# A change to a kernel

A Trainium2 kernel in raw Bass. Each change is traced through the code before it is run; then its result is given, and at the end why.

## The inputs

From the reference program:

~~~python
D_MODEL = 1024
BATCH = 1
SEQ = 512
DEPTH = 1
GRID_W = 64
CTX_LEN = 256
N_FOURIER_GROUPS = 4
FOURIER_GROUP_W = 128
FOURIER_W = N_FOURIER_GROUPS * FOURIER_GROUP_W
N_HEADS = 8
QK_NOPE = 64
QK_ROPE = 32
HEAD_QK = QK_NOPE + QK_ROPE
V_DIM = 64
Q_LORA = 256
KV_LORA = 128
MLA_W = N_HEADS * V_DIM
N_BRANCH = 2
D_FF = 4 * D_MODEL
D_IN = FOURIER_W + Q_LORA + KV_LORA + QK_ROPE + N_BRANCH * D_MODEL
ROPE_THETA = 10000.0
Q_BLOCK = 128
EPS = 1e-6
D_MIX = D_MODEL
D_CONV = D_MIX // 2
D_MLSTM = D_MIX - D_CONV
N_HEADS_2 = 4
HEAD_DIM = D_MLSTM // N_HEADS_2
CONV_WIDTH = 31
QK_CONV_WIDTH = 4
CHUNK = 128
N_GROUPS = 4
EXPERTS_PER_GROUP = 8
N_EXPERTS = N_GROUPS * EXPERTS_PER_GROUP
TOP_K = 2
D_EXPERT = D_MODEL // 2
MOE_BLOCK = 256
F_BIAS_LO = 3.0
F_BIAS_HI = 6.0
D_IN_2 = 2 * D_CONV + 4 * D_MLSTM + 2 * N_HEADS_2
_drawn_inputs = setup_inputs
def setup_inputs(seed=0):
    out = dict(first_inputs(seed))
    for name, value in second_inputs(seed + 1).items():
        if name != "x":
            out[name + "_2"] = value
    return out
def setup_inputs(seed=0):
    import zlib
    import numpy as np
    out = dict(_drawn_inputs(seed))
    spreads = {}
    factors = {'ctx': 3.928,
     'norm1_g': 4.459,
     'b_gate': 8.0,
     'q_norm_g': 8.0,
     'kv_norm_g': 8.0,
     'q_gain': 8.0,
     'k_gain': 8.0,
     'conv_b_2': 3.221,
     'conv_ln_g_2': 4.904,
     'conv_ln_b_2': 4.77,
     'qk_conv_b_2': 5.825,
     'mlstm_norm_g_2': 3.062,
     'norm_ffn_g_2': 2.908,
     'router_group_b_2': 8.0,
     'router_expert_b_2': 5.622,
     'final_norm_g_2': 2.806}
    for name, (base, spread) in spreads.items():
        noise = np.random.default_rng([zlib.crc32(name.encode()), seed]).standard_normal(out[name].shape)
        drawn = base * np.exp(spread * noise) if base else spread * noise
        out[name] = __import__('jax').numpy.asarray(drawn.astype(out[name].dtype))
    for name, factor in factors.items():
        out[name] = (out[name] * factor).astype(out[name].dtype)
    return out
~~~

## The kernel

This version passes the check below. Parts that the changes do not touch are left out, as marked.

~~~python
from contextlib import ExitStack
import concourse.bass as bass
from concourse import mybir
import numpy as np
F32 = mybir.dt.float32
FR = mybir.dt.float32r
BF = mybir.dt.bfloat16
I32 = mybir.dt.int32
U32 = mybir.dt.uint32
ALU = mybir.AluOpType
ACT = mybir.ActivationFunctionType
AX = mybir.AxisListType
P = 128
T = 512
TC = 256
D = 1024
DK = 8
EPS = 1e-6
NEXP = 32
# ... lines 20 to 24 left out
    rows = T // 64
# ... lines 26 to 29 left out
    ac = col[:, None] * freqs[None, :]
# ... lines 31 to 55 left out
    put("iota", np.tile(np.arange(32), (P, 1)))
    put("rev", np.tile(64 - np.arange(32), (P, 1)))
# ... lines 58 to 76 left out
    at, n = {}, 0
    for name, w in VECTORS:
        at[name] = n
# ... lines 80 to 82 left out
    units, at = [], {}
# ... lines 84 to 89 left out
    def wide(key, w, k0, k1, n0, n1, step=256):
# ... lines 91 to 122 left out
        self.make, self.sems, self.count, self.value, self.real = make, {}, {}, {}, False
# ... lines 124 to 134 left out
        assert self.real or key not in self.value, key
        assert not self.real or self.value[key] == (name, n), (key, name, n)
        self.value[key] = (name, n)
    def also(self, name, key):
        self.name(key, name, self.count[name])
    def done(self, *key):
        if key == (None,):
            return None, 0
        if not self.real:
            return None, 0
        name, n = self.value[key]
        return self.sem(name), n
class Engine:
    def __init__(self, book, name, e):
        self.book, self.name, self.e, self.s, self.seen = book, name, e, name, {}
    def stage(self, name):
        self.s = f"{self.name}_{name}"
    def inc(self, *key, on=None):
        return self.book.up(f"{self.name}_{on}" if on else self.s, 1, (self.name,) + key if key else None)
    def also(self, *key):
        self.book.also(self.s, (self.name,) + key)
    def own(self):
        n = self.book.count.get(self.s, 0)
        return (self.book.sem(self.s), n) if self.book.real and n else (None, 0)
    def land(self, sem, *key):
        return self.book.up("dma_" + sem, 16, ("dma",) + (key or (sem,)))
    def wait_ge(self, sem, value):
        if sem is not None and value > 0 and self.seen.get(id(sem), 0) < value:
            self.e.wait_ge(sem, value)
            self.seen[id(sem)] = value
class Bank:
    def __init__(self, i, t, before):
        self.i, self.t, self.before = i, t, before
# ... lines 168 to 172 left out
        self.at = {}
        self.freed, self.held, self.turn = [(None,)] * len(self.tiles), set(), 0
    def take(self, key, freed, hold=False):
        while self.turn in self.held:
            self.turn = (self.turn + 1) % len(self.tiles)
        i = self.turn
        self.turn = (i + 1) % len(self.tiles)
        assert key not in self.at, key
        b = Bank(i, self.tiles[i], self.freed[i])
        self.freed[i] = freed
        if hold:
            self.held.add(i)
        self.at[key] = b
        return b
# ... lines 187 to 194 left out
def build(nc, A, out, ctx):
    def sb(name, shape, dt=F32):
        return ctx.enter_context(nc.sbuf_tensor(name, shape, dt))
    book = Book(lambda name: ctx.enter_context(nc.semaphore(name)))
    done = book.done
# ... lines 200 to 203 left out
    def at(name, off, shape, dt=F32):
        made[name] = made.get(name, 0) + 1
        t = nc.alloc_sbuf_tensor_at(f"{name}{made[name]}", [P] + list(shape), dt, offset=base0 + 4 * off, align_bytes=4)
        return t[tuple(slice(None) for _ in range(len(shape) + 1))]
    O_HH, O_CST, O_SCR, O_RST, O_RAW, O_HL, PH = 4112, 12352, 13712, 14736, 15248, 21392, 33680
    ccols, cw = layout_constants()
    cst = at("cst", O_CST, [cw])
    def C(name):
        o, w = ccols[name]
        return cst[:, o:o + w]
    ident = C("ident")
# ... lines 215 to 226 left out
    rcol = sb("rcol", [P, 16])
    wifs = sb("wifs", [P, 8, 40], FR)
    wifH, wifL = wifs[:, :, 0:36], wifs[:, :, 4:40]
    z4, mp, dec, nml = sb("z4", [4, 128]), sb("mp", [4, 8]), sb("dec", [4, 4]), sb("nml", [4, 4])
    acol, wcol, dbc, ecol = (sb(n, [P, 4, 4]) for n in ("acol", "wcol", "dbc", "ecol"))
# ... lines 232 to 238 stand in the diff
    nst = sb("nst", [P, 4, 4])
# ... lines 240 to 245 stand in the diff
    hd_ = nc.dram_tensor("h_scratch", [T, D], F32, kind="Internal").ap()
    od = nc.dram_tensor("sum_scratch", [T, D], F32, kind="Internal").ap()
    ps = Banks([ctx.enter_context(nc.psum_tensor(f"ps{i}", [P, 512], F32)) for i in range(8)])
# ... lines 249 to 261 left out
    units = []
    FIRST_RAW = {3: PH + 4096, 4: PH + 12192, 5: PH + 10144, 9: PH + 8192}
    FIRST_HALF = {8: (PH, PH + 2048), 9: (PH + 4096, PH + 15456)}
    def stream(view, k, n, split=True):
        u = Unit()
        u.n, u.view, u.split = len(units), view, split
        w = k * n
        if u.n in FIRST_RAW:
            r = Place(FIRST_RAW[u.n])
        else:
            r = raw_ring.pop(0)
            raw_ring.append(r)
        u.place = r.off
        u.flat = at("raw", r.off, [2048])[:, 0:w]
        u.raw = u.flat.rearrange("p (k n) -> p k n", k=k)
        u.raw_before, r.last = r.last, u
        u.blocks, u.half_keys = None, []
        if split:
            if u.n in FIRST_HALF:
                hi, lo = FIRST_HALF[u.n]
                h = Place(hi)
            else:
                h = half_ring.pop(0)
                half_ring.append(h)
                hi, lo = h.off, h.off + 2048
            u.half_off = hi
            u.hi = at("whi", hi, [w], FR).rearrange("p (k n) -> p k n", k=k)
# ... lines 289 to 294 stand in the diff
    block_user = {}
# ... lines 296 to 335 left out
    STEPS = [(n, None, 4 * c + 3) for c, n in enumerate(U_DN[0])]
    STEP_AT = {n: 4 * c for c, n in enumerate(U_DN[0])}
    for ch in range(1, 4):
        for n in U_UP[ch] + U_DN[ch]:
            STEP_AT[n] = STEPS[-1][2] + 1
# ... lines 341 to 349 stand in the diff
    half_ring.append(Place(PH + 12288))
    U_E["u", 0] = expert_units("u", 0)
# ... lines 352 to 363 stand in the diff
    hcH, hcL = at("hcH", PH + 8192, [8, 256], FR), at("hcL", PH + 10240, [8, 256], FR)
# ... lines 365 to 425 left out
    gdiag, R1 = at("gdiag", PH + 12288, [8, 128]), at("R1", PH + 11264, [8, 128], FR)
# ... lines 427 to 439 left out
    O12, Ot, e8 = tmp("O12", 2, 4, 32), tmp("Ot", 8, 32, dt=FR), tmp("e8", 2, 4, 32)
    Og, Og8 = tmp("Og", 8, 64, dt=FR), e8.rearrange("p k i c -> p (k i) c")
# ... lines 442 to 444 left out
    AS, triB, oneB = tmp("AS", 4, 32, dt=BF), tmp("triB", 128, dt=BF), tmp("oneB", 128, dt=BF)
    p12, q12, b12, u12 = keep[:, 8:16], tmp("q12", 8), tmp("b12", 8), tmp("u12", 8)
    cnt, nov, ob, oi = keep[:, 16:48], tmp("nov", 32), tmp("ob", 32), tmp("oi", 32)
# ... lines 448 to 450 left out
    iot, valt = slots[:, 0:128], slots[:, 128:136]
    R1o = at("R1o", O_HL + 8192, [8, 128], FR)
    assert cursor[0] <= PH + 8192 + 3072, cursor
    NXG = 4
    xg = [at("xg", 1024 * i, [1024]) for i in range(NXG)]
    xH = [at("xH", O_HH + 1024 * i, [8, 128], FR) for i in range(2)]
    xL = [at("xL", O_HH + 2048 + 1024 * i, [8, 128], FR) for i in range(2)]
    aH = [at("aH", O_HH + 4096 + 512 * i, [4, 128], FR) for i in range(2)]
# ... lines 459 to 464 stand in the diff
# ... lines 465 to 467 left out
    so = {n: ctx.enter_context(nc.semaphore("o_" + n)) for n in ("ld", "xg", "pe", "act", "dve", "st", "sl", "tab", "step", "one", "made")}
    def tri(w, x):
# ... lines 470 to 493 left out
    NORMS = {0: (8, 512, oneD, 0), 1: (8, 256, oneD, 1), 2: (2, 512, oneQ, 0), 3: (1, 512, oneK, 0),
             4: (1, 256, oneK, 0), 5: (8, 512, oneD, 0), 6: (8, 512, oneD, 0), 11: (4, 512, one5, 0),
             12: (8, 512, oneD, 0)}
    SPREADS = [0, 1, 2, 3, 4, 5, 6, "h0", 11, "h2"]
    SPREADS2 = ["h1", "h3"]
    HOLD = {U_WO[0]: "prepared", U_F[0]: None, U_CG[1]: None}
    def pe_program(p):
# ... lines 501 to 507 left out
        def mod(j, halves=(0, 1)):
            b = ps.take(("mod", j), ("act", "row", j)) if 0 in halves else ps["mod", j]
            for half in halves:
# ... lines 511 to 515 left out
                for k in range(4):
                    kk = 4 * half + k
# ... lines 518 to 703 left out
        for key, mw, m0 in (("kv", 128, 0), ("kr", 32, 128)):
# ... lines 705 to 1235 left out
        p.wait_ge(*done("dve", "AS"))
        p.wait_ge(*done("pool", "bf"))
        p.wait_ge(*done(*b.before))
        for i in range(4):
            e.matmul(b.t[:, i * 32:(i + 1) * 32], triB, AS[:, i, :], start=True, stop=(i == 0))
# ... lines 1241 to 1247 stand in the diff
            if k == 0:
                fill(b, 7)
            p.wait_ge(*done("dve", "R", k))
            p.wait_ge(*done(*b.before))
            for c in range(8):
                if c == 4 and k == 0:
                    p.wait_ge(*done("dve", "Rb"))
                ins = e.matmul(b.t[:, 0:n], R1[:, c, :], vals[:, c, :], start=(c == 0), stop=(c == 7))
            ins.then_inc(*p.inc("tab", k))
        token_major(3)
        table(0, 32, Ot)
# ... lines 1259 to 1265 stand in the diff
                    fill(b, 12)
                p.wait_ge(*done("dma", "xg", x))
                p.wait_ge(*done(*b.before))
                for d in range(4):
                    ins = e.transpose(b.t[:, d * 128:(d + 1) * 128], xg[x % NXG][:, (4 * q + d) * 128:(4 * q + d + 1) * 128], ident)
                ins.then_inc(*p.inc("x4", x, q))
        def half_mm(x, what, h):
            r = x % 2
            n = U_E[what, x][h]
            u = units[n]
            b = ps.take(("e" + what, x), ("dve", what, x)) if h == 0 else ps["e" + what, x]
            if x == 0 and what == "g" and h == 0:
                fill(b, 3)
            p.wait_ge(*done("dve", "xL", x, h))
            p.wait_ge(*done("dve", "lo", n))
            p.wait_ge(*done(*b.before))
            for k in range(4):
                kk = 4 * h + k
                for i, (l, w) in enumerate(tri((xH[r][:, kk, :], xL[r][:, kk, :]), (u.hi[:, k, :], u.lo[:, k, :]))):
# ... lines 1285 to 1290 stand in the diff
            p.wait_ge(*done(*b.before))
            for d in range(4):
# ... lines 1293 to 1298 stand in the diff
            for h in range(2):
# ... lines 1300 to 1302 left out
                for q in range(2):
                    p.wait_ge(*done(*bs[q].before))
                    for k in range(2):
                        kk = 2 * h + k
                        prs = tri((aH[r][:, kk, :], aL[r][:, kk, :]),
                                  (u.hi[:, k, q * 512:(q + 1) * 512], u.lo[:, k, q * 512:(q + 1) * 512]))
                        for i, (l, w) in enumerate(prs):
                            ins = e.matmul(bs[q].t[:, :], l, w, start=(kk == 0 and i == 0), stop=(kk == 3 and i == 2))
# ... lines 1311 to 1313 left out
        turn_x(0)
# ... lines 1315 to 1336 stand in the diff
        overflow(p, o_pe, (("act", "y", NEXP - 1, 1), ("dve", "aL", NEXP - 1)))
    def act_program(p):
        e = p.e
        ahead, at_ = 2, [0]
        def convert(n):
            u = units[n]
            at_[0] = n + 1
            if not u.split:
                return
            p.wait_ge(*done("dma", "u", n))
            for key in u.half_keys:
                p.wait_ge(*done(*key))
            if HOLD.get(n):
                p.wait_ge(*done("pe", HOLD[n]))
            if n in AFTER:
                for key in AFTER[n]:
                    p.wait_ge(*done(*key))
# ... lines 1354 to 1359 stand in the diff
            use(U_MOD[j][1])
            p.wait_ge(*done("pe", "use", U_MOD[j][1]))
            if j != MODS[0]:
                p.wait_ge(*done("pe", "modT", MODS[MODS.index(j) - 1]))
            e.activation(rowbuf[:, :], ps["mod", j].t[0:4, :], ACT.Copy).then_inc(*p.inc("row", j))
        def square(n, d, src, *before):
            p.wait_ge(*done(*before) if d < 2 else done("pe", "sum", n, d - 2))
            e.activation(scr[:, d % 2, 0:NORMS[n][1]], src, ACT.Square).then_inc(*p.inc("sq", n, d))
        def root(n):
            nd, width, _, place = NORMS[n]
            nt = width // 128
            p.wait_ge(*done("pe", "sum", n, nd - 1))
            e.activation(rcol[:, 4 * place:4 * place + nt], ps["norm", n].t[:, 0:nt], ACT.Sqrt, bias=eps[:, :]).then_inc(
# ... lines 1373 to 1393 left out
        def copy(out_, in_, by):
            e.activation(out_, in_, ACT.Copy).then_inc(*by)
# ... lines 1396 to 1698 left out
        e.activation(t0_, t0_, ACT.Exp, scale=-1.0).then_inc(*p.inc("t0", 1))
# ... lines 1700 to 1712 left out
        e.activation(em, em, ACT.Exp, scale=-1.0).then_inc(*p.inc("em"))
# ... lines 1714 to 1848 left out
        for m in (6, 7):
            p.wait_ge(*done("pe", "gN", m))
            for i in range(4):
                e.activation(hN[:, i, m * 128:(m + 1) * 128], ps["gN", m].t[:, i * 128:(i + 1) * 128], ACT.Copy,
                             scale=rcol[:, i:i + 1]).then_inc(*p.inc("gN", m, i))
# ... lines 1854 to 1860 left out
        def turn_x(x):
            r = x % 2
            for q in range(2):
                p.wait_ge(*done("pe", "x4", x, q))
                if x > 1:
                    p.wait_ge(*done("pe", "use", U_E["u", x - 2][1]))
                else:
                    p.wait_ge(*done("pe", "out2", 7))
                copy(xH[r][:, 4 * q:4 * q + 4, :], ps["x4", x, q].t[:, :].rearrange("p (d c) -> p d c", d=4), p.inc("xH", x, q))
        turn_x(0)
        p.wait_ge(*done("act", "xN", 7))
        for h in range(2):
            e.dma_start(od.rearrange("(i p) d -> p i d", p=P)[:, 2 * h:2 * h + 2, :], xN[:, 2 * h:2 * h + 2, :]).then_inc(
                *p.land("od%d" % h, "od", h))
        p.wait_ge(*done("dve", "ee"))
        e.activation(ee, ee, ACT.Exp).then_inc(*p.inc("ee"))
        e.activation(dd, dd, ACT.Exp).then_inc(*p.inc("dd"))
# ... lines 1878 to 1883 stand in the diff
                p.wait_ge(*done("pe", "a", x - 2))
            e.activation(ac[x % 2], ps["eg", x].t[:, :], ACT.Sigmoid).then_inc(*p.inc("sig", x))
        def turned(x):
            p.wait_ge(*done("pe", "a", x))
            if x > 1:
                p.wait_ge(*done("pe", "use", U_E["d", x - 2][1]))
            copy(aH[x % 2], ps["ea", x].t[:, :].rearrange("p (d c) -> p d c", d=4), p.inc("aH", x))
        def gated(x):
            p.wait_ge(*done("pe", "use", U_E["d", x][1]))
# ... lines 1893 to 1923 stand in the diff
        p.wait_ge(*done("dve", "ovi"))
        overflow(p, o_act, (("pe", "use", U_E["d", NEXP - 1][1]), ("dve", "aL", NEXP - 1)))
        p.stage("final")
        e.activation(warm[:, :], eps[:, :], ACT.Sqrt).then_inc(*p.inc("warm", "f"))
        def rooted(i):
            e.activation(fs[:, 4 + i:5 + i], fs[:, i:i + 1], ACT.Sqrt, bias=eps[:, :], scale=1.0 / 1024).then_inc(
                *p.inc("frt", i))
        for i in range(4):
            p.wait_ge(*done("dma", "ga", i))
# ... lines 1933 to 1935 left out
    def dve_program(p):
        e = p.e
        ahead, at_ = 2, [0]
        def convert(n):
            u = units[n]
            at_[0] = n + 1
            if not u.split:
                return
            p.wait_ge(*done("act", "hi", n))
# ... lines 1945 to 1950 stand in the diff
            use(U_MOD[j][1])
            v = ps["modT", j].t[:, 0:16].rearrange("p (i q c) -> p i q c", i=4, q=2)
            p.wait_ge(*done("pe", "modT", j))
            if j != MODS[0]:
                p.wait_ge(*done("dve", "mod", MODS[MODS.index(j) - 1]))
# ... lines 1956 to 1985 left out
        def spread(s, col_, nt):
            own, dst = (SPREADS2, sqs) if s in SPREADS2 else (SPREADS, rst)
# ... lines 1988 to 1996 left out
        def inverse(n):
            _, width, _, place = NORMS[n]
# ... lines 1999 to 2010 left out
        def normed(n, src, gain, shift, hi, lo, before, d0=0, d1=8):
# ... lines 2012 to 2036 left out
        def copy(out_, in_, by):
            e.tensor_copy(out_, in_).then_inc(*by)
        def TT(out_, a, b, op, *key):
            e.tensor_tensor(out_, a, b, op).then_inc(*p.inc(*key))
        def TS(out_, a, s1, s2, op0, op1=None, key=()):
            if op1 is None:
                e.tensor_scalar(out_, a, s1, None, op0).then_inc(*p.inc(*key))
            else:
                e.tensor_scalar(out_, a, s1, s2, op0, op1).then_inc(*p.inc(*key))
# ... lines 2046 to 2331 left out
        def project(name, ns, scale, before, norm=None, gain=None, shift=None, coming=None, behind=None):
# ... lines 2333 to 2650 left out
        iota = C("iota")
# ... lines 2652 to 2673 left out
        p.wait_ge(*done("dma", "slots"))
        e.scalar_tensor_tensor(out=Ot, in0=valt.unsqueeze(2).broadcast_to([P, 8, 32]), scalar=-4097.0, in1=O8, op0=ALU.add,
                               op1=ALU.mult).then_inc(*p.inc("Ot"))
        p.wait_ge(*done("pe", "pos"))
        pos = ps["pos",].t[:, 0:128].rearrange("p (i c) -> p i c", i=4)
        for k in range(2):
            TT(e8[:, k], pos, O12[:, k], ALU.mult)
        p.wait_ge(*p.own())
        e.tensor_reduce(p12, e8.rearrange("p k i c -> p (k i) c"), AX.X, ALU.add).then_inc(*p.inc())
# ... lines 2683 to 2694 stand in the diff
        for lim in (256.5, 384.5):
            TS(oi, cnt, lim, None, ALU.is_gt)
            p.wait_ge(*p.own())
            TT(nov, nov, oi, ALU.add)
            p.wait_ge(*p.own())
# ... lines 2700 to 2705 stand in the diff
        p.stage("moe")
        ahead = 3
        def turn_x(x):
            r = x % 2
            for q in range(2):
                p.wait_ge(*done("act", "xH", x, q))
                TT(xL[r][:, 4 * q:4 * q + 4, :], ps["x4", x, q].t[:, :].rearrange("p (d c) -> p d c", d=4),
                   xH[r][:, 4 * q:4 * q + 4, :].bitcast(F32), ALU.subtract, "xL", x, q)
        turn_x(0)
        p.wait_ge(*done("act", "dd"))
        e.tensor_reduce(pg, ee, AX.X, ALU.add).then_inc(*p.inc())
# ... lines 2717 to 2723 left out
        p.wait_ge(*p.own())
        TT(Og8, O8, gk.rearrange("p k i -> p (k i)").unsqueeze(2).broadcast_to([P, 8, 32]), ALU.mult)
        p.wait_ge(*p.own())
        copy(Og[:, :, 0:32], Og8, p.inc())
        p.wait_ge(*p.own())
# ... lines 2729 to 2731 left out
        turn_x(1)
        gates_ = ps["tab", 1].t
        p.wait_ge(*done("pe", "tab", 1))
# ... lines 2735 to 2740 stand in the diff
            TT(ac[r], ac[r], ps["eg", x].t[:, :], ALU.mult, "g", x)
            p.wait_ge(*done("dve", "g", x))
            p.wait_ge(*done("pe", "use", U_E["u", x][1]))
            TT(ac[r], ac[r], ps["eu", x].t[:, :], ALU.mult, "u", x)
        def lower_a(x):
# ... lines 2746 to 2772 stand in the diff
        p.stage("final")
        p.wait_ge(*done("dma", "fg"))
# ... lines 2775 to 2781 left out
    def pool_program(p):
# ... lines 2783 to 2854 left out
        for j in range(MIXED, 31):
            if j > MIXED + 1:
                p.wait_ge(*done("pe", "conv", j - 2))
            e.tensor_scalar(diag[j % 2], ident, col("conv_w_2", j * 4 + 3), None, ALU.mult).then_inc(*p.inc("diag", j))
        p.stage("route")
# ... lines 2860 to 2865 stand in the diff
            if x >= NXG:
                p.wait_ge(*done("pe", "x4", x - NXG, 1))
            else:
                p.wait_ge(*done("dve", "idt"))
                p.wait_ge(*done("pe", "xN", 2 * x + 1))
                p.wait_ge(*done("act", "rs", 12))
# ... lines 2872 to 2883 stand in the diff
            if x:
                p.wait_ge(*done("dma", "yb", x - 1))
# ... lines 2886 to 2905 stand in the diff
    def sp_program(p):
        e = p.e
        p.stage("start")
        def load(n):
# ... lines 2910 to 2916 left out
            if n == U_E["g", 1][1]:
                for i in range(4):
                    p.wait_ge(*done("act", "hN", i, 0))
                    e.dma_start(hd_[i * 128:(i + 1) * 128, 0:768], hN[:, i, 0:768]).then_inc(*p.land("hd0", "hd", 0, i))
                p.wait_ge(*done("act", "gN", 7))
                e.dma_start(hd_[:, 768:1024].rearrange("(i p) d -> p i d", p=P), hN[:, :, 768:1024]).then_inc(
# ... lines 2923 to 2929 stand in the diff
                p.wait_ge(*done("pe", "gates"))
            if n == U_OUT[0]:
                p.wait_ge(*done("pe", "modT", 11))
                p.wait_ge(*done("pe", "st", 0, 5))
# ... lines 2934 to 2940 stand in the diff
        for n in (8, 9, 4, 5, 6, 7):
            load(n)
        e.dma_start(ctxT, A["ctx"]).then_inc(*p.land("c"))
# ... lines 2944 to 2950 left out
        for i in range(4):
            p.wait_ge(*done("dve", "res", i))
            e.dma_start(out[0, i * 128:(i + 1) * 128, :], Y[:, i, :]).then_inc(*p.land("out", "out", i))
        p.wait_ge(*done("dma", "out", 3))
        e.nop()
    def brought_back(p):
# ... lines 2957 to 2959 left out
        p.wait_ge(*done("act", "past"))
# ... lines 2961 to 2970 stand in the diff
        e = p.e
        if book.real:
            n = e.value_load(ovi[0:1, 8:9], min_val=0, max_val=NOV)
            def blocks(j):
                with e.If(n > j):
# ... lines 2976 to 2985 stand in the diff
            blocks(0)
        e.nop().then_inc(*p.inc("past"))
    def o_sp(e, j):
        if j:
            e.wait_ge(so["pe"], NPE * j)
        else:
            e.dma_start(slots, A["slots"]).then_inc(so["sl"], 16)
# ... lines 2993 to 2995 left out
        e.dma_start(dst, A["experts"][bass.ds(v, 1)].rearrange("a s p n -> p (a s) n")).then_inc(so["ld"], 16)
    def o_pool(e, j):
# ... lines 2998 to 3002 left out
        e.indirect_dma_start(out=OXG, out_offset=None, in_=hd_[:, :],
                             in_offset=bass.IndirectOffsetOnAxis(ap=idt[:, c:c + 1], axis=0), bounds_check=T - 1,
                             oob_is_err=False).then_inc(so["xg"], 16)
        e.wait_ge(so["act"], NACT * (j + 1))
        e.indirect_dma_start(out=od[:, :], out_offset=bass.IndirectOffsetOnAxis(ap=idt[:, c:c + 1], axis=0), in_=OYB,
                             in_offset=None, bounds_check=T - 1, oob_is_err=False, compute_op=ALU.add).then_inc(so["st"], 16)
# ... lines 3009 to 3065 left out
        rev, j7, iota = C("rev")[:, 0:32], C("j7"), C("iota")
# ... lines 3067 to 3147 left out
    book.count, book.real = {}, True
# ... lines 3149 to 3183 left out
    units, _ = unit_table()
# ... lines 3185 to 3188 left out
    experts = np.zeros((NEXP, 6, P, 2048), np.float32)
# ... lines 3190 to 3225 left out
~~~

## The check

Each version is built for the chip and then run in the instruction-level simulator with its race detector on. The run must end, and the outputs must be finite and agree with the reference within bounds. A version can fail by a data race, a semaphore race, a deadlock, NaN or inf, wrong values, a read of memory that it has not written, or a refusal by the build. The simulator fills memory that was never written with NaN and refuses most reads of bytes that still belong to an earlier tile.

## Change 1, to the kernel above

~~~diff
--- before.py
+++ after.py
@@ -232,7 +232,6 @@
     rb = sb("rb", [P, 36])
     ovi = sb("ovi", [1, 16], I32)
     idt, gsl = sb("idt", [P, NBLK], U32), sb("gsl", [P, NBLK])
-    idh = sb("idh", [P, 4], U32)
     keep = sb("keep", [P, 48])
     fs = sb("fs", [P, 8])
     sqs = sb("sqs", [P, 512])
@@ -240,6 +239,11 @@
     dmax, vsum = sb("dmax", [P, 16]), sb("vsum", [P, 16])
     scr = at("scr", O_SCR, [2, 512])
     rst = at("rst", O_RST, [512])
+    idp, idq = at("idp", O_SCR, [NEXP], U32), at("idq", O_SCR + 32, [NEXP], U32)
+    gsp, gsq = at("gsp", O_SCR + 64, [NEXP]), at("gsq", O_SCR + 96, [NEXP])
+    place, pick, keyr = (at(n, O_SCR + 128 + 32 * i, [NEXP]) for i, n in enumerate(("place", "pick", "keyr")))
+    keyc, halfc, eid = at("keyc", O_SCR + 224, [2]), at("halfc", O_SCR + 226, [1]), at("eid", O_SCR + 232, [NEXP], I32)[0:1]
+    tT, gT = at("tT", O_SCR + 264, [256]), at("gT", O_SCR + 520, [256])
     mod_sum = {j: (sqs, rst)[j % 2] for j in range(4, 12)}
     xT = at("xT", 0, [DK, T])
     hH, hL = at("hH", O_HH, [DK, T], FR), at("hL", O_HH + 4096, [DK, T], FR)
@@ -289,6 +293,7 @@
             u.lo = at("wlo", lo, [w], FR).rearrange("p (k n) -> p k n", k=k)
             u.half_keys = [("pe", "use", h.last.n)] if h.last else []
             h.last = u
+        u.expert = None
         units.append(u)
         return u.n
     BLOCKS = ("a11", "s2", "s1", "s3", "a12", "a22", "s4")
@@ -341,9 +346,19 @@
             STEPS += [(n, j, STEP_AT[n] + j) for j in range(7)] if n in WINOGRAD else [(n, None, STEP_AT[n] + 3)]
     U_QK, U_CG, U_CA, U_V, U_O, U_OUT2 = (order[n] for n in ("qk", "cg", "ca", "v", "o", "out2"))
     MODS = MOD_FIRST
+    def small(x):
+        return x > 2 and x % 2 == 1
+    def expert_unit(what, x, h):
+        k, n = (2, 1024) if what == "d" else (4, 512)
+        i = 2 * "gud".index(what) + h
+        u = stream(A["experts"][x, i] if x < 2 else None, k, n, not small(x))
+        units[u].expert = None if x < 2 else (x, i)
+        return u
     def expert_units(what, x):
-        k, n = (2, 1024) if what == "d" else (4, 512)
-        return [stream(A["experts"][x, 2 * "gud".index(what) + h], k, n) for h in range(2)]
+        return [expert_unit(what, x, h) for h in range(2)]
+    def pair_units(x):
+        made_ = [expert_unit(what, x, h) for h in range(2) for what in "gu"]
+        return made_[0::2], made_[1::2]
     half_ring.insert(0, Place(third.off))
     U_E = {("g", 0): expert_units("g", 0)}
     raw_ring.append(Place(PH + 6144))
@@ -352,12 +367,18 @@
     for x in range(1, NEXP):
         if x == 2:
             raw_ring.append(Place(PH + 8192))
-        U_E["g", x] = expert_units("g", x)
+        if small(x):
+            U_E["g", x], U_E["u", x] = pair_units(x)
+        else:
+            U_E["g", x] = expert_units("g", x)
         if x == 1:
             raw_ring[0:0] = [Place(PH), Place(PH + 2048)]
-        for what in "du" if x + 1 < NEXP else "ud":
-            U_E[what, x - (what == "d")] = expert_units(what, x - (what == "d"))
+        U_E["d", x - 1] = expert_units("d", x - 1)
+        if not small(x):
+            U_E["u", x] = expert_units("u", x)
     U_E["d", NEXP - 1] = expert_units("d", NEXP - 1)
+    split_order = [u.n for u in units if u.split]
+    split_at = [sum(1 for m in split_order if m <= n) - 1 for n in range(len(units))]
     FIFTH = min(u.n for u in units if u.place == PH + 8192 and u.n > U_OUT2[3])
     AFTER = {U_KV: (("dve", "lo", 3),), U_E["g", 0][0]: (("pe", "den", 3), ("pe", "sum", 11, 3)), U_E["g", 1][1]: (("pe", "gN", 7),)}
     ctxT = at("ctxT", PH + 6144, [8, 256])
@@ -459,6 +480,8 @@
     aL = [at("aL", O_HH + 5120 + 512 * i, [4, 128], FR) for i in range(2)]
     ac = [at("ac", O_HH + 6144 + 512 * i, [512]) for i in range(2)]
     yb = [at("yb", o, [1024]) for o in (O_HH + 7168, PH + 4096, PH + 5120)]
+    xS, aS = at("xS", O_HH + 1024, [8, 64]), at("aS", O_HH + 4608, [4, 64])
+    sgS = at("sgS", O_HH + 3072, [4, 64])
     OW = at("OW", O_RAW, [3, 4096])
     OXT, OAT = at("OXT", O_HH, [8, 128]), at("OAT", O_HH + 4096, [4, 128])
     OXG, OAC, OYB = xg[0], ac[0], yb[0]
@@ -1241,7 +1264,9 @@
             for j in range(i):
                 e.matmul(b.t[:, i * 32:(i + 1) * 32], oneB, AS[:, j, :], start=False, stop=(j == i - 1))
         for j in range(4):
-            ins = e.matmul(b.t[:, 128:160], oneB, AS[:, j, :], start=(j == 0), stop=(j == 3))
+            e.matmul(b.t[:, 128:160], oneB, AS[:, j, :], start=(j == 0), stop=(j == 3))
+        for j in range(4):
+            ins = e.matmul(b.t[0:32, 160:161], AS[:, j, :], oneB[:, 0:1], start=(j == 0), stop=(j == 3))
         ins.then_inc(*p.inc("pos"))
         def table(k, n, vals):
             b = ps.take(("tab", k), ("dve", "tab", k))
@@ -1259,7 +1284,70 @@
         for m in range(4, 8):
             token_major(m)
         p.stage("moe")
+        def by_expert():
+            b = ps.take(("byexp",), ("dve", "gT"))
+            p.wait_ge(*done("dve", "R", 1))
+            p.wait_ge(*done(*b.before))
+            for c in range(8):
+                e.matmul(b.t[0:32, 0:128], Ot[:, c, :], R1[:, c, :], start=(c == 0), stop=(c == 7))
+            for c in range(8):
+                ins = e.matmul(b.t[0:64, 128:256], Og[:, c, :], R1[:, c, :], start=(c == 0), stop=(c == 7))
+            ins.then_inc(*p.inc("byexp"))
+        def by_place():
+            b = ps.take(("place",), ("dve", "perm"))
+            p.wait_ge(*done("dve", "pick"))
+            p.wait_ge(*done(*b.before))
+            e.matmul(b.t[0:1, 128:160], valt[0:32, 0:1], pick[0:32, :], start=True, stop=True).then_inc(*p.inc("eid"))
+            p.wait_ge(*done("dve", "gT"))
+            for i, v in enumerate((tT[0:32, 0:128], tT[0:32, 128:256], gT[0:32, 0:128], gT[0:32, 128:256])):
+                ins = e.matmul(b.t[:, 32 * i:32 * i + 32], v, pick[0:32, :], start=True, stop=True)
+            ins.then_inc(*p.inc("place"))
+        def turn_small(x):
+            b = ps.take(("x4", x, 0), ("dve", "xL", x, 0))
+            p.wait_ge(*done("dma", "xg", x))
+            p.wait_ge(*done(*b.before))
+            for d in range(8):
+                ins = e.transpose(b.t[:, d * 64:(d + 1) * 64], xg[x % NXG][0:64, d * 128:(d + 1) * 128], ident[0:64, 0:64])
+            ins.then_inc(*p.inc("x4", x, 0))
+            p.also("x4", x, 1)
+        def pair(x, h):
+            g, u = units[U_E["g", x][h]], units[U_E["u", x][h]]
+            b = ps.take(("gu", x), ("act", "gu", x)) if h == 0 else ps["gu", x]
+            p.wait_ge(*done("dve", "xL", x, 0))
+            p.wait_ge(*done("dma", "u", g.n))
+            p.wait_ge(*done("dma", "u", u.n))
+            p.wait_ge(*done(*b.before))
+            for k in range(4):
+                kk = 4 * h + k
+                e.matmul(b.t[0:64, :], xS[:, kk, :], g.raw[:, k, :], start=(kk == 0), stop=(kk == 7), tile_position=(0, 0))
+                ins = e.matmul(b.t[64:128, :], xS[:, kk, :], u.raw[:, k, :], start=(kk == 0), stop=(kk == 7),
+                               tile_position=(0, 64))
+            ins.then_inc(*p.inc("use", u.n))
+            p.also("use", g.n)
+        def turn_pair(x):
+            b = ps.take(("ea", x), ("dve", "aL", x))
+            p.wait_ge(*done("act", "gu", x))
+            p.wait_ge(*done(*b.before))
+            for d in range(4):
+                ins = e.transpose(b.t[:, d * 128:(d + 1) * 128], ac[1][:, d * 128:(d + 1) * 128], ident)
+            ins.then_inc(*p.inc("a", x))
+        def down_small(x):
+            b = ps.take(("ed", x, 0), ("act", "y", x, 0))
+            p.wait_ge(*done("dve", "aL", x))
+            p.wait_ge(*done(*b.before))
+            for h in range(2):
+                u = units[U_E["d", x][h]]
+                p.wait_ge(*done("dma", "u", u.n))
+                for k in range(2):
+                    kk = 2 * h + k
+                    e.matmul(b.t[0:64, :], aS[:, kk, :], u.raw[:, k, 0:512], start=(kk == 0), stop=(kk == 3),
+                             tile_position=(0, 0))
+                    ins = e.matmul(b.t[64:128, :], aS[:, kk, :], u.raw[:, k, 512:1024], start=(kk == 0), stop=(kk == 3),
+                                   tile_position=(0, 64))
+                ins.then_inc(*p.inc("use", u.n))
         def turn_x(x):
+            if small(x):
+                return turn_small(x)
             for q in range(2):
                 b = ps.take(("x4", x, q), ("dve", "xL", x, q))
                 if x == 0 and q == 0:
@@ -1285,6 +1373,8 @@
                     ins = e.matmul(b.t[:, :], l, w, start=(kk == 0 and i == 0), stop=(kk == 7 and i == 2))
             ins.then_inc(*p.inc("use", n))
         def turn_a(x):
+            if small(x):
+                return turn_pair(x)
             r = x % 2
             b = ps.take(("ea", x), ("dve", "aL", x))
             p.wait_ge(*done("dve", "u", x))
@@ -1293,6 +1383,8 @@
                 ins = e.transpose(b.t[:, d * 128:(d + 1) * 128], ac[r][:, d * 128:(d + 1) * 128], ident)
             ins.then_inc(*p.inc("a", x))
         def down(x, between=None):
+            if small(x):
+                return down_small(x)
             r = x % 2
             bs = [ps.take(("ed", x, q), ("act", "y", x, q)) for q in range(2)]
             p.wait_ge(*done("dve", "aL", x))
@@ -1315,22 +1407,27 @@
         half_mm(0, "g", 0)
         half_mm(0, "g", 1)
         table(1, 64, Og)
+        by_expert()
         turn_x(1)
         for x in range(NEXP):
-            half_mm(x, "u", 0)
-            half_mm(x, "u", 1)
+            if not small(x):
+                half_mm(x, "u", 0)
+                half_mm(x, "u", 1)
+            if x == 0:
+                by_place()
             if x + 1 < NEXP:
-                half_mm(x + 1, "g", 0)
-                turn_a(x)
-                half_mm(x + 1, "g", 1)
+                for h in range(2):
+                    if small(x + 1):
+                        pair(x + 1, h)
+                    else:
+                        half_mm(x + 1, "g", h)
+                    if h == 0:
+                        turn_a(x)
             if x == NEXP - 2:
-                half_mm(x + 1, "u", 0)
-                half_mm(x + 1, "u", 1)
                 down(x, lambda: turn_a(x + 1))
                 down(x + 1)
                 break
-            if x + 2 < NEXP:
-                turn_x(x + 2)
+            turn_x(x + 2)
             down(x)
         p.stage("over")
         p.wait_ge(*done("dve", "ovi"))
@@ -1354,6 +1451,9 @@
             e.activation(u.hi, u.raw, ACT.Copy).then_inc(*p.inc("hi", n, on="hi"))
         def use(n):
             while at_[0] <= min(n + ahead, len(units) - 1) and not (at_[0] in HOLD and at_[0] > n):
+                convert(at_[0])
+        def use_split(n):
+            while split_at[at_[0] - 1] < min(split_at[n] + 3, len(split_order) - 1):
                 convert(at_[0])
         def row(j):
             use(U_MOD[j][0])
@@ -1878,6 +1978,18 @@
         for n in U_E["g", 0]:
             use(n)
         turn_x(1)
+        def paired(x):
+            p.wait_ge(*done("pe", "use", U_E["u", x][1]))
+            p.wait_ge(*done("pe", "a", x - 2))
+            copy(ac[1], ps["gu", x].t[:, :], p.inc("gu", x))
+        def sigmoid_small(x):
+            p.wait_ge(*done("pe", "a", x))
+            if x > 3:
+                p.wait_ge(*done("dve", "aL", x - 2))
+            else:
+                p.wait_ge(*done("pe", "use", U_E["u", 1][1]))
+            e.activation(sgS, ps["ea", x].t[:, :].rearrange("p (d c) -> p d c", d=4)[:, :, 0:64], ACT.Sigmoid).then_inc(
+                *p.inc("sig", x))
         def sigmoid(x):
             p.wait_ge(*done("pe", "use", U_E["g", x][1]))
             if x > 1:
@@ -1893,31 +2005,43 @@
             if x > 2:
                 p.wait_ge(*done("dma", "yb", x - 3))
             p.wait_ge(*done("dve", "tab", 1))
+            if x > 1:
+                p.wait_ge(*done("dve", "perm"))
+            if small(x):
+                e.activation(yb[x % 3][:, 0:512], ps["ed", x, 0].t[:, :], ACT.Copy, scale=gsq[:, x:x + 1]).then_inc(
+                    *p.inc("y", x, 0))
+                p.also("y", x, 1)
+                return
+            g = gsl if x < 2 else gsp
             for q in range(2):
                 e.activation(yb[x % 3][:, q * 512:(q + 1) * 512], ps["ed", x, q].t[:, :], ACT.Copy,
-                             scale=gsl[:, x:x + 1]).then_inc(*p.inc("y", x, q))
+                             scale=g[:, x:x + 1]).then_inc(*p.inc("y", x, q))
         sigmoid(0)
         for x in range(NEXP - 1):
             if x == 8:
-                p.wait_ge(*done("pe", "tab", 1))
+                p.wait_ge(*done("pe", "byexp"))
                 e.dma_start(fgb, A["final_rows"]).then_inc(*p.land("fg"))
-            for n in U_E["u", x]:
-                use(n)
-            if x:
-                use(U_E["g", x + 1][0])
-            turned(x)
-            use(U_E["g", x + 1][0])
-            use(U_E["g", x + 1][1])
-            if x + 2 < NEXP:
-                use(U_E["d", x][0])
+            if small(x):
+                sigmoid_small(x)
+            else:
+                for n in U_E["u", x]:
+                    use_split(n)
+                if x:
+                    use_split(U_E["g", x + 1][0])
+                turned(x)
+            use_split(U_E["g", x + 1][0])
+            use_split(U_E["g", x + 1][1])
+            use_split(U_E["d", x][0])
+            if x + 2 < NEXP and not small(x + 2):
                 turn_x(x + 2)
-                use(U_E["d", x][1])
+            if small(x + 1):
+                paired(x + 1)
+                use_split(U_E["d", x][1])
+                if x == NEXP - 2:
+                    sigmoid_small(x + 1)
+            else:
+                use_split(U_E["d", x][1])
                 sigmoid(x + 1)
-            else:
-                use(U_E["u", x + 1][1])
-                sigmoid(x + 1)
-                use(U_E["d", x][1])
-                turned(x + 1)
             gated(x)
         gated(NEXP - 1)
         p.stage("over")
@@ -1945,6 +2069,9 @@
             e.tensor_tensor(u.lo, u.raw, u.hi.bitcast(F32), ALU.subtract).then_inc(*p.inc("lo", n, on="lo"))
         def use(n):
             while at_[0] <= min(n + ahead, len(units) - 1) and not (at_[0] in HOLD and at_[0] > n):
+                convert(at_[0])
+        def use_split(n):
+            while split_at[at_[0] - 1] < min(split_at[n] + 3, len(split_order) - 1):
                 convert(at_[0])
         def mod(j):
             use(U_MOD[j][0])
@@ -2683,12 +2810,11 @@
         p.wait_ge(*p.own())
         TT(R1[:, 0:4, :], b8(iot, 128)[:, 0:4, :], p12[:, 0:4].unsqueeze(2).broadcast_to([P, 4, 128]), ALU.is_equal, "R", 0)
         TT(R1[:, 4:8, :], b8(iot, 128)[:, 4:8, :], p12[:, 4:8].unsqueeze(2).broadcast_to([P, 4, 128]), ALU.is_equal, "Rb")
+        e.scalar_tensor_tensor(out=keyc[0:32, 0:1], in0=ps["pos",].t[0:32, 160:161], scalar=32.0, in1=valt[0:32, 0:1],
+                               op0=ALU.mult, op1=ALU.subtract).then_inc(*p.inc("keyc"))
         copy(cnt, ps["pos",].t[:, 128:160], p.inc("cnt"))
         p.wait_ge(*done("pe", "tab", 0))
         e.tensor_scalar(idt[:, 0:32], ps["tab", 0].t[:, 0:32], 4096.0, None, ALU.add).then_inc(*p.inc("idt"))
-        for q in range(2):
-            e.tensor_scalar(idh[:, 2 * q:2 * q + 2], ps["tab", 0].t[:, NEXP - 2:NEXP], 4096.0 + 0.5 * q, 2.0, ALU.add,
-                            ALU.mult).then_inc(*p.inc("idh", q))
         p.also("tab", 0)
         p.wait_ge(*p.own())
         TS(nov, cnt, 128.5, None, ALU.is_gt)
@@ -2700,6 +2826,21 @@
         e.tensor_reduce(ovf[:, 0:1], nov, AX.X, ALU.add).then_inc(*p.inc())
         p.wait_ge(*p.own())
         copy(ovi[:, 8:9], ovf[0:1, 0:1], p.inc("ovi"))
+        kc, kr_ = keyc[0:32, 0:1], keyr[0:32, :]
+        e.scalar_tensor_tensor(out=kr_, in0=cnt[0:32, :], scalar=32.0, in1=C("rev")[0:32, 0:32], op0=ALU.mult,
+                               op1=ALU.add).then_inc(*p.inc())
+        e.scalar_tensor_tensor(out=kc, in0=C("tri")[0:32, 2:3], scalar=1.0e6, in1=kc, op0=ALU.mult, op1=ALU.add).then_inc(
+            *p.inc())
+        p.wait_ge(*p.own())
+        TS(kr_[:, 0:2], kr_[:, 0:2], 1.0e6, None, ALU.add)
+        TS(kc, kc, 65.0, None, ALU.add)
+        p.wait_ge(*p.own())
+        TS(kr_, kr_, kc, None, ALU.is_gt)
+        p.wait_ge(*p.own())
+        e.tensor_reduce(keyc[0:32, 1:2], kr_, AX.X, ALU.add).then_inc(*p.inc())
+        p.wait_ge(*p.own())
+        p.wait_ge(*done("pool", "place"))
+        TS(pick[0:32, :], place[0:32, :], keyc[0:32, 1:2], None, ALU.is_equal, key=("pick",))
         convert(U_E["u", 0][0])
         p.stage("moe")
         ahead = 3
@@ -2735,6 +2876,27 @@
         copy(gsl[:, 0:32], gates_[:, 0:32], p.inc())
         p.wait_ge(*p.own())
         TT(gsl[:, 0:32], gsl[:, 0:32], gates_[:, 32:64], ALU.add, "tab", 1)
+        def permute():
+            p.wait_ge(*done("pe", "eid"))
+            TS(eid[:, :], ps["place",].t[0:1, 128:160], -1.0, None, ALU.add, key=("eid",))
+            p.wait_ge(*done("pe", "place"))
+            t = ps["place",].t
+            TS(idp[:, :], t[:, 0:32], 4096.0, None, ALU.add)
+            TS(idq[:, :], t[:, 32:64], halfc[:, 0:1], 2.0, ALU.add, ALU.mult)
+            copy(gsp[:, :], t[:, 64:96], p.inc())
+            copy(gsq[:, :], t[:, 96:128], p.inc("perm"))
+        t = ps["byexp",].t
+        p.wait_ge(*done("pe", "byexp"))
+        p.wait_ge(*done("pe", "use", U_E["g", 0][1]))
+        for o_, w_ in ((0, 128), (128, 64), (192, 64)):
+            copy(tT[0:32, o_:o_ + w_], t[0:32, 0:w_], p.inc())
+        copy(gT[0:32, 128:256], t[32:64, 128:256], p.inc())
+        p.wait_ge(*p.own())
+        TT(gT[0:32, 0:128], gT[0:32, 128:256], t[0:32, 128:256], ALU.add)
+        p.wait_ge(*p.own())
+        for o_ in (128, 192):
+            copy(gT[0:32, o_:o_ + 64], gT[0:32, 0:64], p.inc())
+        p.also("gT")
         def silu(x):
             r = x % 2
             p.wait_ge(*done("act", "sig", x))
@@ -2746,27 +2908,36 @@
             r = x % 2
             p.wait_ge(*done("act", "aH", x))
             TT(aL[r], ps["ea", x].t[:, :].rearrange("p (d c) -> p d c", d=4), aH[r].bitcast(F32), ALU.subtract, "aL", x)
-        for x in range(NEXP - 1):
-            if x:
-                use(U_E["u", x][0])
+        def turn_small(x):
+            p.wait_ge(*done("pe", "x4", x, 0))
+            p.wait_ge(*done("pe", "use", U_E["u", x - 2][1]))
+            copy(xS, ps["x4", x, 0].t[:, :].rearrange("p (d c) -> p d c", d=8), p.inc("xL", x, 0))
+        def silu_small(x):
+            v = ps["ea", x].t[:, :].rearrange("p (d c) -> p d c", d=4)
+            p.wait_ge(*done("act", "sig", x))
+            TT(sgS, sgS, v[:, :, 0:64], ALU.mult, "g", x)
+            p.wait_ge(*done("dve", "g", x))
+            p.wait_ge(*done("pe", "use", U_E["d", x - 2][1]))
+            TT(aS, sgS, v[:, :, 64:128], ALU.mult, "aL", x)
+        for x in range(NEXP):
+            if small(x):
+                silu_small(x)
             else:
-                use(U_E["u", x][0])
-            silu(x)
-            use(U_E["u", x][1])
-            if x:
-                use(U_E["g", x + 1][0])
-            lower_a(x)
-            use(U_E["g", x + 1][0])
-            use(U_E["g", x + 1][1])
-            if x + 2 < NEXP:
-                use(U_E["d", x][0])
-                turn_x(x + 2)
-                use(U_E["d", x][1])
-        use(U_E["u", NEXP - 1][0])
-        silu(NEXP - 1)
-        use(U_E["u", NEXP - 1][1])
-        lower_a(NEXP - 1)
-        use(U_E["d", NEXP - 1][1])
+                use_split(U_E["u", x][0])
+                silu(x)
+                use_split(U_E["u", x][1])
+                if x:
+                    use_split(U_E["g", x + 1][0])
+                if x == 0:
+                    permute()
+                lower_a(x)
+            if x + 1 < NEXP:
+                use_split(U_E["g", x + 1][0])
+                use_split(U_E["g", x + 1][1])
+                use_split(U_E["d", x][0])
+                if x + 2 < NEXP:
+                    (turn_small if small(x + 2) else turn_x)(x + 2)
+                use_split(U_E["d", x][1])
         p.stage("over")
         p.wait_ge(*done("dve", "ovi"))
         overflow(p, o_dve, (("pe", "use", U_E["d", NEXP - 1][1]), ("act", "y", NEXP - 1, 1)))
@@ -2860,6 +3031,12 @@
         p.wait_ge(*done("pe", "var", 3))
         e.tensor_copy(triB, C("tri")).then_inc(*p.inc("tri"))
         e.tensor_copy(oneB, one1[:, :]).then_inc(*p.inc("bf"))
+        p.wait_ge(*done("pe", "sum", 12, 7))
+        pl, io = (v.rearrange("p (a b) -> p a b", b=2) for v in (place[:, :], C("iota")))
+        e.memset(place[:, 0:2], -1.0).then_inc(*p.inc())
+        e.tensor_scalar(pl[:, 1:16, 0], io[:, 1:16, 0], 0.5, 1.0, ALU.mult, ALU.add).then_inc(*p.inc())
+        e.tensor_scalar(pl[:, 1:16, 1], io[:, 1:16, 1], -0.5, 32.5, ALU.mult, ALU.add).then_inc(*p.inc())
+        e.tensor_scalar(halfc[:, 0:1], C("tri")[:, 64:65], -0.5, 4096.5, ALU.mult, ALU.add).then_inc(*p.inc("place"))
         p.stage("moe")
         def gather(x):
             r = x % NXG
@@ -2872,12 +3049,16 @@
                 p.wait_ge(*done("dve", "mid"))
                 p.wait_ge(*done("dma", "hd", 0, 3))
                 p.wait_ge(*done("dma", "hd", 1))
-            e.indirect_dma_start(out=xg[r], out_offset=None, in_=hd_[:, :],
-                                 in_offset=bass.IndirectOffsetOnAxis(ap=idt[:, x:x + 1], axis=0), bounds_check=T - 1,
+            if x > 1:
+                p.wait_ge(*done("dve", "perm"))
+            n = 64 if small(x) else 128
+            rows = (idt if x < 2 else idp)[0:n, x:x + 1]
+            e.indirect_dma_start(out=xg[r][0:n, :], out_offset=None, in_=hd_[:, :],
+                                 in_offset=bass.IndirectOffsetOnAxis(ap=rows, axis=0), bounds_check=T - 1,
                                  oob_is_err=False).then_inc(*p.land("xg%d" % r, "xg", x))
         for x in range(4):
             gather(x)
-        for x in range(NEXP - 2):
+        for x in range(NEXP):
             if x + 4 < NEXP:
                 gather(x + 4)
             p.wait_ge(*done("act", "y", x, 1))
@@ -2886,20 +3067,16 @@
             else:
                 p.wait_ge(*done("dma", "od", 0))
                 p.wait_ge(*done("dma", "od", 1))
-            e.indirect_dma_start(out=od[:, :], out_offset=bass.IndirectOffsetOnAxis(ap=idt[:, x:x + 1], axis=0),
-                                 in_=yb[x % 3], in_offset=None, bounds_check=T - 1, oob_is_err=False,
-                                 compute_op=ALU.add).then_inc(*p.land("yb%d" % (x % 3), "yb", x))
-        for x in range(NEXP - 2, NEXP):
-            for q in range(2):
-                p.wait_ge(*done("dve", "idh", 1))
-                p.wait_ge(*done("act", "y", x, q))
-                p.wait_ge(*(done("dma", "yb", x - 1) if x == NEXP - 2 else done("dma", "yb", x - 1, q)))
-                c = 2 * q + x - (NEXP - 2)
+            if small(x):
                 e.indirect_dma_start(out=od.rearrange("t (q d) -> (t q) d", q=2),
-                                     out_offset=bass.IndirectOffsetOnAxis(ap=idh[:, c:c + 1], axis=0),
-                                     in_=yb[x % 3][:, q * 512:(q + 1) * 512], in_offset=None, bounds_check=2 * T - 1,
-                                     oob_is_err=False, compute_op=ALU.add).then_inc(
-                    *p.land("yb%d_%d" % (x % 3, q), "yb", x, q))
+                                     out_offset=bass.IndirectOffsetOnAxis(ap=idq[:, x:x + 1], axis=0),
+                                     in_=yb[x % 3][:, 0:512], in_offset=None, bounds_check=2 * T - 1, oob_is_err=False,
+                                     compute_op=ALU.add).then_inc(*p.land("yb%d" % (x % 3), "yb", x))
+            else:
+                rows = (idt if x < 2 else idp)[:, x:x + 1]
+                e.indirect_dma_start(out=od[:, :], out_offset=bass.IndirectOffsetOnAxis(ap=rows, axis=0),
+                                     in_=yb[x % 3], in_offset=None, bounds_check=T - 1, oob_is_err=False,
+                                     compute_op=ALU.add).then_inc(*p.land("yb%d" % (x % 3), "yb", x))
         p.stage("over")
         p.wait_ge(*done("dve", "ovi"))
         overflow(p, o_pool, (("act", "y", NEXP - 1, 1),))
@@ -2923,7 +3100,7 @@
                     *p.land("hd1", "hd", 1))
                 p.wait_ge(*done("dma", "xg", 0))
             if n == FIFTH:
-                p.wait_ge(*done("dve", "tab", 1))
+                p.wait_ge(*done("dve", "perm"))
             if n in U_E["d", 0]:
                 p.wait_ge(*done("dma", "od", n - U_E["d", 0][0]))
             if n == U_WO[0]:
@@ -2934,7 +3111,14 @@
             if n == U_OUT[1]:
                 p.wait_ge(*done("pe", "v", 7))
                 p.wait_ge(*done("dve", "lo", U_OUT[0]))
-            e.dma_start(u.flat, u.view).then_inc(*p.land("raw%d" % u.place, "u", n))
+            view = u.view
+            if u.expert:
+                x, i = u.expert
+                p.wait_ge(*done("dve", "eid"))
+                if book.real:
+                    v = e.value_load(eid[0:1, x:x + 1], min_val=0, max_val=NEXP - 1)
+                    view = A["experts"][bass.ds(v, 1), i].rearrange("a p n -> p (a n)")
+            e.dma_start(u.flat, view).then_inc(*p.land("raw%d" % u.place, "u", n))
         for n in range(4):
             load(n)
         e.dma_start(xT, A["x"]).then_inc(*p.land("x"))
@@ -2961,10 +3145,8 @@
         p.wait_ge(*done("dve", "past"))
         p.wait_ge(*done("pool", "past"))
         p.wait_ge(*done("pe", "use", U_E["d", NEXP - 1][1]))
-        p.wait_ge(*done("dma", "yb", NEXP - 3))
-        for x in range(NEXP - 2, NEXP):
-            for q in range(2):
-                p.wait_ge(*done("dma", "yb", x, q))
+        for x in range(NEXP - 3, NEXP):
+            p.wait_ge(*done("dma", "yb", x))
         for i in range(4):
             e.dma_start(Y[:, i, :], od[i * 128:(i + 1) * 128, :]).then_inc(*p.land("ga%d" % i, "ga", i))
     def overflow(p, body, first):
@@ -2976,10 +3158,8 @@
                     if j == 0:
                         for key in first:
                             e.wait_ge(*done(*key))
-                        e.wait_ge(*done("dma", "yb", NEXP - 3))
-                        for x in range(NEXP - 2, NEXP):
-                            for q in range(2):
-                                e.wait_ge(*done("dma", "yb", x, q))
+                        for x in range(NEXP - 3, NEXP):
+                            e.wait_ge(*done("dma", "yb", x))
                     body(e, j)
                     if j + 1 < NOV:
                         blocks(j + 1)
~~~

### Trace

1. Hunks in order, without judgement.
- Tensors: `idh` goes. `idp, idq, gsp, gsq, place, pick, keyr, keyc, halfc, eid, tT, gT` are laid over `scr`.
- Units: `small(x)` (odd, x > 2), `expert_unit`, `pair_units`, `split_at`. Small experts' units are unsplit.
- `xS, aS, sgS` are laid over `xH[1], aH[1], xL[1]`.
- PE: a count column in `pos`, then `by_expert`, `by_place`, `turn_small`, `pair`, `turn_pair`, `down_small`, and a new main loop.
- ACT: `use_split`, `paired`, `sigmoid_small`, gains `gsp/gsq`.
- DVE: ranking, `eid`, `permute`, `gT`, `turn_small`, `silu_small`.
- Pool: `place`, `halfc`, gathers of 64 rows, half-row scatters.
- SP: a register-held expert index. The `yb` waits are one key per expert.

2. Do the overlays fit and are they free? `scr` is 1024 words, 13712 to 14736. The pieces are idp 0, idq 32, gsp 64, gsq 96, place 128, pick 160, keyr 192, keyc 224–226, halfc 226, eid 232–264, tT 264–520, gT 520–776. None overlap. The old content is the squares, last read by `("pe","sum",12,7)`. Pool waits for exactly that before `place`. DVE's first write, `keyc`, follows `pos`, and routing comes after norm 12. Other uses of `scr` in left-out lines are not visible. Closed on the printed lines.

3. Is the rank right? `Ot` uses valt−4097 and `idt` adds 4096, so valt[p,0] = p+1. `keyc` = 32·cnt − (p+1), later +65, giving 32·cnt+64−p. `kr_` = 32·cnt+64−e, because `rev` is 64−e. The keys match. Experts 0 and 1 get 1e6 on both sides if `tri[p,2]` is 1 for p < 2, as a strict prefix matrix gives; that definition is left out. All numbers are integers below 2^24, which the Trainium skill's VectorE page calls exact. The others rank 2..31. `place`: x=2→2, x=3→31, x=4→3, x=30→16, x=31→17, so each rank appears once.

4. Can a small expert hold more than 64 tokens? Small places have ranks 17..31. If rank 17 had 65, ranks 2..17 would be 16 experts with at least 65 each, 1040 in all. There are only 512·2 = 1024 assignments. So 64 rows always suffice, and larger experts keep the 128 rows plus overflow.

5. Tables. `by_expert` gives [expert, slot] for indices, and gate high and low parts in rows 0..31 and 32..63. `gT[0:32,128:256]` takes the low rows, an own-wait follows, the sum goes to 0:128, another wait, then two copies of slots 0..63. `tT` repeats likewise. `by_place` multiplies by the one-hot `pick`. `idq` is (v+4096)·2 below partition 64 and +1 above, matching the two halves of `down_small`. An empty slot gives 8192 against a bound of 1023, so it is skipped; in `idp` it is 4096 against 511. `eid` is (e+1)−1. For x = 0, 1 it is −1, but only x ≥ 2 is loaded.

6. PSUM groups. The count column `b.t[0:32,160:161]` opens with start after every other group in the bank has ended; only bits are cleared. `pair` interleaves two groups in one bank, partitions 0..63 and 64..127. The skill's PSUM page makes groups in different quadrants independent and allows column tiles to share a bank. xS and the raw units are F32 on both operands, M=64 matches tile columns 0 and 64, and each instruction writes 512 fp32, one bank.

7. Bank `place`: can DVE read `eid` while PE writes the same bank? PE issues the `eid` matmul into cols 128:160, then waits only for `gT`, then four matmuls into cols 0:128. DVE waits for `("pe","eid")` and reads `t[0:1,128:160]`. No wait makes PE hold the later matmuls for that read. The bytes are disjoint, and start clears bits, not data, so the value survives. By bank, quadrant 0 is shared without an order.

8. Would they meet in time? `gT` is finished before DVE reaches `silu(0)`. That waits for `U_E["u",0][1]`, the instruction after which PE goes straight into `by_place`: five small matmuls. Meanwhile DVE runs a 512-wide TT and `use_split(U_E["u",0][1])`, whose target index 3+3 = 6 includes a 2048-wide subtract for `d0[0]`. PE should be done well before DVE reads. An actual collision is unlikely; a detector ordering by whole bank could still object. It stays the open risk.

9. Reuse of the overlays. x=3: `xS` is written after use of u1[1]; `sgS` after `pe a 3` and use of u1[1], the last reader of `xL[1]`; `aS` after use of d1[1]. x=5: `sgS` waits for `dve aL 3`, `xS` for u3[1], `aS` for d3[1]. `ac[1]` is written by `paired(x)` after `pe a x−2`. DVE reads `ea` only after `sig`. Closed.

10. Deadlock through `FIFTH` and `eid`? Units of x ≥ 2 load only after `eid`. Before `permute`, DVE converts up to split index 6 (g0 0–1, u0 2–3, g1 4–5, d0 6). That is static experts 0 and 1, so nothing DVE needs waits on `eid`. `by_place` needs `pick` and `gT`, both earlier on DVE. No cycle.

11. Middle trip. The unit order is u2, g3/u3 interleaved, d2, g4, d3, u4, pair 5, d4. At x=3 ACT and DVE want `d4[0]` after `g4[1]` (9+3 = 12). With seven raw places, which the visible appends and the O_RAW span suggest, its place was d3[1]'s, freed by `down_small(3)`. That needs `sig 3` and `aL 3`, both issued before this conversion, and g4's halves, converted at x=2. It proceeds. The load's own release wait is left out; unsplit units already existed through `split`.

12. Last trip. PE at x=30 runs pair(31), `down(30, turn_pair(31))`, `down_small(31)`. ACT converts d30[1], runs `paired(31)`, then `sigmoid_small(31)`, then both gated. DVE ends with `silu_small(31)`. Every awaited key comes from an earlier instruction. `use_split` stops at the last split unit. Pool scatters x on `yb x−1`, and both the final read and the overflow wait for 29, 30, 31.

13. Unwritten rows in `xg`? Skipped gather rows keep old bytes of `xT`'s region or earlier gathers, which are finite, and their destination is out of bounds. 180 `value_load` calls on SP could meet a register limit; `o_sp` already loads in this style, and the limit is not shown.

14. Weighing: the arithmetic, slots and waits close. The riskiest new access is `TS(eid...)` beside the `place` matmuls, with disjoint columns and DVE's `lo` subtract in between to separate them in time. The forecast is a pass, with a bank conflict as the main alternative.

Verdict before the run: it passes the check (chance of passing: 68 in 100).

### Result

The version failed with a data race.

~~~text
PsumBankConflict: PSUM bank conflict (core 0): DVE READ(ps4) and the earlier PE WRITE(ps4) both use PSUM bank 4, partitions 0-31, and nothing orders them: the earlier instruction is PE instruction #5238 and engine DVE is only synchronized with PE instructions through #5234.
Prior Instruction I-6794 :  PE Matmult out=[dt.float32@ps4_set+96:[[512, 128], [1, 32]]] in=[dt.float32@pick1_57_set:[[32, 32], [1, 32]], dt.float32@gT1_63_set+128:[[256, 32], [1, 128]]] start_tensor_calc=True stop_tensor_calc=True tile_size=(32, 128) tile_position=(0, 0)  update:S[pe_moe]++1
Current Instruction I-13593 : DVE TensorScalarPtr wait:S[pe_moe]>=11 out=[dt.int32@eid1_61_set:[[32, 1], [1, 32]]] in=[dt.float32@ps4_set+128:[[512, 1], [1, 32]], -1] op0=AluOpType.add reverse0=False op1=AluOpType.bypass reverse1=False apply_transpose=False is_tensor_scalar_addr=False is_scalar_tensor_tensor=False is_tensor_tensor_scan=False negate_second_output=False  update:S[dve_moe]++1
~~~

## Trying a fix

Step 7 found this: DVE's `TS(eid...)` (I-13593), released at `pe_moe` 11, reads `ps4` while PE's unordered #5238, a `gT` by `pick` matmul, writes it. The read must follow `("pe", "place")`, PE's last write there; `gT` already precedes `permute`, so waiting on DVE creates no cycle.

~~~diff
--- before.py
+++ after.py
@@ -2878,7 +2878,6 @@
         TT(gsl[:, 0:32], gsl[:, 0:32], gates_[:, 32:64], ALU.add, "tab", 1)
         def permute():
-            p.wait_ge(*done("pe", "eid"))
+            p.wait_ge(*done("pe", "place"))
             TS(eid[:, :], ps["place",].t[0:1, 128:160], -1.0, None, ALU.add, key=("eid",))
-            p.wait_ge(*done("pe", "place"))
             t = ps["place",].t
             TS(idp[:, :], t[:, 0:32], 4096.0, None, ALU.add)
~~~

With the wait on `("pe", "place")`, all five matmuls of `by_place` precede DVE's first read, and the next use of the bank already waits for `perm`. PE needs only `pick`, `gT` and the old bank release, all earlier, so no cycle appears. The run stopped early in the expert phase, so faults in the paired experts, the register-held loads or the half-row scatters may still be hidden. A pass is the likelier outcome. Chance of passing: 80 in 100.

The patched version passed the check.

The run confirms that ordering `eid`'s read after `("pe", "place")` removes the conflict and that no other fault stops the check; the patched version was not run on a chip. The patch cures the fault. It gives up the overlap of that read with the last four matmuls, and SP's loads that wait for `("dve", "eid")` now follow those matmuls too. Keeping the one bank and its release at `perm` needed no further mend.

## Why change 1 failed

Accesses by two engines to one PSUM bank and 32-partition quadrant need an order even when their columns are disjoint, as the Trainium skill's PSUM page states. A signal on an early matmul covers that matmul, not later ones to the same bank. Before the change `by_place` and its early signal did not exist; `pos` and `table` each signal once, on their last matmul.

On a chip the PSUM page reports `PSUM_COLLISION`, status 1004 and mostly wrong read data when such accesses overlap. Whether they would overlap here is not run, but no wait prevents it.

The trace in hindsight. Step 7 found the exact pair: "By bank, quadrant 0 is shared without an order." Step 8 kept it as "the open risk" but discounted it on timing: "PE should be done well before DVE reads." Taking that estimate as a ground for a pass was the error. Five matmuls being short supplies no semaphore edge.

The printed code settled it: `permute` read after `("pe","eid")`, before its wait for `("pe","place")`, and nothing held PE until the read. Step 14 repeated the mistake by citing disjoint columns and separation in time, and its "the arithmetic, slots and waits close" is false for this bank, where a wait is missing.

Step 10 holds for the repair as well: `pick` and `gT`, which `by_place` waits for, come earlier on DVE, so the patched version could wait for `("pe","place")` without a cycle.

To carry over. When one PSUM bank receives several results with separate signals, check that every later TensorE write to that bank and quadrant is ordered against another engine's read of an earlier result. Either the read waits for the last of those writes, as in the repair, or the later writes wait for the read, or the results go to separate banks or quadrants; disjoint columns or an estimate of timing do not replace this.
